# A change to a kernel

A Trainium2 kernel in raw Bass. Each change is traced through the code before it is run; then its result is given, and at the end why.

## The inputs

From the reference program:

~~~python
D_MODEL = 1024
BATCH = 1
SEQ = 128
DEPTH = 2
DEC_BATCH = 1
DEC_SEQ = 512
PAST_LEN = 128
GRID_W = 64
HEAD_DIM = 64
A_HEADS = 8
A_KV_HEADS = 2
B_HEADS = 8
NA_ROWS = 8
NA_COLS = 16
Q_BLOCK = 128
ROPE_THETA = 10000.0
D_INNER = 2 * D_MODEL
SSD_HEAD_DIM = 64
SSD_HEADS = D_INNER // SSD_HEAD_DIM
SSD_GROUPS = 4
SSD_STATE = 128
SSD_CONV = 5
SSD_CHUNK = 128
D_FF = 2816
N_MOD = 9
N_ATTN_LAYERS = (DEPTH + 1) // 2
N_SSD_LAYERS = DEPTH // 2
EPS = 1e-6
A_Q = A_HEADS * HEAD_DIM
A_KV = A_KV_HEADS * HEAD_DIM
B_W = B_HEADS * HEAD_DIM
ATTN_IN = A_Q + 2 * A_KV + 3 * B_W
ATTN_OUT = A_Q + B_W
SSD_BC = SSD_GROUPS * SSD_STATE
SSD_CONV_DIM = D_INNER + 2 * SSD_BC
SSD_IN = D_INNER + SSD_CONV_DIM + 2 * SSD_HEADS
kernel_name = "hybrid_flow_gqa_natten_ssd_macaron"
~~~

The reference program's inputs, by name, type and shape:

~~~text
x_prompt: float32 [1, 128, 1024]
x_sample: float32 [1, 512, 1024]
cache_attn_k: float32 [1, 1, 128, 2, 64]
cache_attn_v: float32 [1, 1, 128, 2, 64]
cache_na_k: float32 [1, 1, 128, 8, 64]
cache_na_v: float32 [1, 1, 128, 8, 64]
state_ssd_fwd: float32 [1, 1, 32, 64, 128]
state_ssd_bwd: float32 [1, 1, 32, 64, 128]
c: float32 [1, 1024]
c_ctx: float32 [1024]
w_mod: float32 [2, 1024, 9216]
b_mod: float32 [2, 9216]
norm_pre: float32 [2, 3, 1024]
norm_post: float32 [2, 3, 1024]
ffn_w_gate: float32 [2, 2, 1024, 2816]
ffn_w_up: float32 [2, 2, 1024, 2816]
ffn_w_down: float32 [2, 2, 2816, 1024]
attn_w_in: float32 [1, 1024, 2304]
attn_w_out: float32 [1, 1024, 1024]
attn_q_norm: float32 [1, 64]
attn_k_norm: float32 [1, 64]
na_rpb: float32 [1, 8, 15, 31]
ssd_w_in: float32 [1, 1024, 5184]
ssd_conv_w: float32 [1, 5, 3072]
ssd_conv_b: float32 [1, 3072]
ssd_dt_bias: float32 [1, 64]
ssd_a_log: float32 [1, 2, 32]
ssd_d: float32 [1, 32]
ssd_norm: float32 [1, 2048]
ssd_w_out: float32 [1, 2048, 1024]
~~~

## The kernel

This version passes the check below. Parts that the changes do not touch are left out, as marked.

~~~python
import concourse.bass as bass
from concourse import mybir
from contextlib import ExitStack
import numpy as np
F32 = mybir.dt.float32
F32R = mybir.dt.float32r
ACT = mybir.ActivationFunctionType
ALU = mybir.AluOpType
AXX = mybir.AxisListType.X
D = 1024
KD = D // 128
CTX, LAT = 128, 512
T = CTX + LAT
# ... lines 14 to 23 left out
BLK = T // 128
ZT, XT, BCT = 16, 16, 8
# ... lines 26 to 39 left out
def phases_of(s):
# ... lines 41 to 48 left out
    return [Phase("sz", s, AHEAD, KD, "F", "sz", freer="act"), Phase("sdt", s, 1, KD, "M", "sdt"),
            Phase("szB", s, ZT - AHEAD, KD, "M", "sz", AHEAD, freer="act"), Phase("sx", s, XT + BCT, KD, "M", "sx"),
            Phase("soutA", s, KD, KD, "M", "soutA"),
            Phase("soutB", s, KD, KD, "L", "soutB")]
def units_of(phases):
    units = []
    for p in phases:
# ... lines 56 to 63 left out
        else:
            order = [*range(XT, p.N), *range(XT)] if p.name == "sx" else range(p.N)
# ... lines 66 to 75 left out
        u.before = [tenant[b] for b in u.banks if b in tenant]
# ... lines 77 to 99 left out
GROUPS, GH = 4, 8
LATE = (4, 3, 2)
PREPASS = [(j, g) for g in range(GROUPS) for j in LATE]
ITEMS = [(j, g) for j in range(BLK) for g in range(GROUPS)]
STATES = [(j, g, 1) for j, g in PREPASS] + [(j, g, w) for j, g in ITEMS for w in ((0, 1) if j == 0 else (0,) if j < BLK - 1 else ())]
# ... lines 105 to 123 left out
        job.before = []
# ... lines 125 to 130 left out
def build(nc, d, subs):
# ... lines 132 to 147 left out
    with ctx:
# ... lines 149 to 190 left out
        vt = at("vt", [128, BLK, 128], 55296)
# ... lines 192 to 206 left out
        xs = at("xs", [128, XT + BCT, T], 0)
# ... lines 208 to 212 left out
        dtt = at("dtt", [128, BLK, 64], 83968)
        da = at("da", [128, BLK, 64], 85248)
        wdt = at("wdt", [128, 2, BLK, 32], 86528)
        cd = at("cd", [128, BLK, 64], 87808)
        dtr = at("dtr", [128, T], 89088)
        cw = at("cw", [128, 24, 6], 91648)
        svec = at("svec", [128, 2 * XT + 64 + 1], 92224)
        dvec, gvec, arow, dtb = svec[:, 0:XT], svec[:, XT:2 * XT], svec[:, 32:96], svec[:, 96:97]
# ... lines 221 to 226 left out
        ec = at("ec", [128, 2, BLK, 32], 89088)
        lndt = at("lndt", [128, BLK, 64], 90368)
        cols_a = mflat[:, 0:1280].rearrange("p (j r) -> p j r", j=BLK)
        cols_d = nbuf[:, T:3 * T].rearrange("p (j r) -> p j r", j=BLK)
# ... lines 231 to 252 left out
        P = ctx.enter_context(nc.psum_tensor("P", [128, 8, 512], F32))
# ... lines 254 to 347 left out
        cb_done = sem("cb_done")
        xw_done = sem("xw_done")
        s_sum = sem("s_sum")
        s_done = sem("s_done")
# ... lines 352 to 354 left out
        m_done = sem("m_done")
# ... lines 356 to 380 left out
        def chunk(j):
            return slice(128 * j, 128 * j + 128)
# ... lines 383 to 393 left out
        def y_bank(i):
            return 7 if ITEMS[i][0] == BLK - 1 and i % 2 else 6
# ... lines 396 to 434 left out
        def _(sp):
# ... lines 436 to 484 left out
            def ssd_states(p):
# ... lines 486 to 491 left out
                for i, (j, g) in enumerate(ITEMS):
                    if i >= 2:
                        sp.wait_ge(y_done, i - 1)
                    sp.dma_start(zin[:, i % 2, :, :], d["zspill"][4 * g:4 * g + 4][:, :, chunk(j)].rearrange("f p t -> p f t")).then_inc(z_back[i % 2], 16)
                    if 1 <= i <= GROUPS:
                        for w in range(2):
                            k = 2 * (i - 1) + w
                            sp.wait_ge(s_done, len(PREPASS) + k + 1)
                            sp.dma_start(d["s_ctx"][w][:, 512 * (i - 1):512 * i], so[:, k % 4, :]).then_inc(st_out[k % 4], 16)
                sp.wait_ge(y_done, len(ITEMS))
# ... lines 502 to 528 left out
        def _(pool):
# ... lines 530 to 537 left out
            def blocks(j, t):
                n = 2 * j + t
                if n == 0:
                    pool.wait_ge(rows_done, 2)
                    pool.wait_ge(unit_done, by_name["soutA", 4].u0)
                    pool.wait_ge(xs_done, XT + BCT + 2)
                if n >= 2:
                    pool.wait_ge(seg_done, 2 * (GROUPS * (j - 1) + 2 * t + 2))
                G.tensor_tensor(rk[t].rearrange("p (h l) -> p h l", h=GH), bc_mid(rk_rows[:, t, chunk(j)], GH), bc_last(hmask, 128),
# ... lines 547 to 551 left out
            def offs(i):
                pool.wait_ge(offm_done, i - GROUPS + 1)
                G.tensor_tensor(toff[:, i % 2, 0:512], toff[:, i % 2, 0:512], toff[:, i % 2, 512:1024], ALU.add).then_inc(off_sum, 1)
            def squares(i):
                j, g = ITEMS[i]
# ... lines 557 to 559 left out
                if g == 0:
                    G.tensor_tensor(ssq[:, chunk(j)], sq4[:, 0:128], sq4[:, 128:256], ALU.add).then_inc(g_add, 1)
                else:
# ... lines 563 to 565 left out
                    G.tensor_tensor(ssq[:, chunk(j)], ssq[:, chunk(j)], sq4[:, 0:128], ALU.add).then_inc(g_add, 1)
            def scan():
                blocks(0, 0)
                blocks(0, 1)
                for i in range(-1, len(ITEMS)):
                    nxt = i + 1
                    if nxt < len(ITEMS):
                        both(nxt, 0)
                        if ITEMS[nxt][0]:
# ... lines 575 to 578 left out
                    if nxt < len(ITEMS):
                        j, g = ITEMS[nxt]
                        if g % 2 and j + 1 < BLK:
                            blocks(j + 1, g // 2)
                squares(len(ITEMS) - 1)
# ... lines 584 to 607 left out
        def _(act):
# ... lines 609 to 735 left out
                load_bias(1)
                for i in range(len(jobs) + 1):
                    if i and jobs[i - 1].kind != "gl":
                        shares(jobs[i - 1])
                    if i < len(jobs):
                        exps(jobs[i])
                        if jobs[i].kind == "nl" and jobs[i].b == 3 and jobs[i].t < 2:
                            load_bias(jobs[i].t + 2)
                    if i:
                        turn(jobs[i - 1])
            def convolved(u):
                q, n = u.u - u.p.u0, u.n
                b = q % 2
                if n == 20:
                    for i in range(4):
                        act.wait_ge(z_out[i], 16 * len(z_units[i::4]))
                act.wait_ge(conv_done, q + 3)
                nc.scalar.activation(xs[:, n, 0:CTX], cv[:, b, 0:CTX], ACT.Silu)
                nc.scalar.activation(xs[:, n, CTX:T], cv[:, b, CTX + 4:T + 4], ACT.Silu).then_inc(xs_done, 1)
            def decays(m):
                A = nc.scalar.activation
                if m == 0:
                    act.wait_ge(sp_dve, 1)
                    A(ex[0:64, :], neg[0:64, :], ACT.Exp).then_inc(sp_act, 1)
                    act.wait_ge(sp_dve, 2)
                    A(sp_ln[0:64, :], up[0:64, :], ACT.Ln).then_inc(sp_act, 1)
                    act.wait_ge(ssd_in, 64)
                    A(arow, arow, ACT.Exp).then_inc(sp_act, 1)
                    nc.scalar.copy(identr, ident)
                    nc.scalar.copy(tmaskr, tmask)
                if m == 2:
                    act.wait_ge(dt_floor, 1)
                    A(lndt[:, :, :], lndt[:, :, :], ACT.Ln).then_inc(ln_done, 1)
                if m == 3:
                    act.wait_ge(dec_sum, 1)
                    A(wdt[:, :, :, :], P[:, 6, 0:320].rearrange("p (w j h) -> p w j h", w=2, j=BLK), ACT.Exp).then_inc(dec_exp, 1)
                    A(cd[:, :, :], P[:, 7, 0:320].rearrange("p (j h) -> p j h", j=BLK), ACT.Exp).then_inc(dec_exp, 1)
                if m == 4:
                    act.wait_ge(dec_sum, 2)
                    A(ec[:, :, :, :], P[:, 6, 0:320].rearrange("p (w j h) -> p w j h", w=2, j=BLK), ACT.Exp).then_inc(dec_exp, 1)
                if m in (5, 6):
                    act.wait_ge(rows_sum, m - 4)
                    if m == 6:
                        act.wait_ge(rows_done, 1)
                    nc.scalar.copy(hi_rows.bitcast(F32R), flat(3)[:, 0:T]).then_inc(rows_hi, 1)
            def scan():
                A = nc.scalar.activation
                act.wait_ge(xs_done, XT + BCT + 2)
                for g in range(GROUPS):
                    act.wait_ge(b_tr, g + 1)
                    if g:
                        act.wait_ge(s_sum, len(LATE) * g)
                    nc.scalar.copy(btok[:, 0:128 * len(LATE)], P[:, 5, 0:128 * len(LATE)]).then_inc(b_cp, 1)
                def tokens_of(j):
                    act.wait_ge(b_tr, GROUPS + j + 1)
                    act.wait_ge(s_sum, sum(1 for x in STATES[len(PREPASS):] if x[0] < j) + len(PREPASS))
                    nc.scalar.copy(btok[:, :], P[:, 7, :]).then_inc(b_cp, 1)
                def exps(i, hf):
                    act.wait_ge(seg_done, 2 * i + hf + 1)
                    if i >= 2:
                        act.wait_ge(diag_done, i - 1)
                    A(em[:, i % 2, 512 * hf:512 * hf + 512], P[:, 0, :], ACT.Exp).then_inc(e_done, 1)
                    if i or hf:
                        act.wait_ge(em_add, 2 * i + hf)
                    A(eb, P[:, 1, :], ACT.Exp).then_inc(e_done, 1)
                def square_y(i):
                    j, g = ITEMS[i]
                    act.wait_ge(y_done, i + 1)
                    if i:
                        act.wait_ge(g_add, i)
                    nc.scalar.square(sq4[:, :].rearrange("p (q l) -> p q l", q=4), xs[:, 4 * g:4 * g + 4, chunk(j)]).then_inc(g_sq, 1)
                for i in range(-1, len(ITEMS)):
                    nxt = i + 1
                    if nxt < len(ITEMS):
                        act.wait_ge(x_tr, len(PREPASS) + nxt + 1)
                        if nxt >= 2:
                            act.wait_ge(diag_done, nxt - 1)
                            act.wait_ge(xw_done, max(n for n, x in enumerate(STATES) if n >= len(PREPASS) and x[0:2] <= ITEMS[nxt - 2]) + 1)
                        nc.scalar.copy(xtok[:, nxt % 2, :], P[:, 2, :]).then_inc(x_cp, 1)
                        exps(nxt, 0)
# ... lines 816 to 824 stand in the diff
                    nc.scalar.copy((xh if f < KD else yh)[:, f % KD, :], xs[:, f, :]).then_inc(y_high, 1)
                for f in range(KD):
                    high_y(f)
                square_y(len(ITEMS) - 1)
                for f in range(KD, ZT):
                    high_y(f)
            for c in range(2):
                for q in range(2):
                    act.wait_ge(cond_spread, 2 * c + q + 1)
                    nc.scalar.activation(sc[c][:, 512 * q:512 * q + 512], P[:, 2 * c + q, :], ACT.Silu).then_inc(silu_c, 1)
                if c == 0:
                    act.wait_ge(cols_in, 16)
                    nc.scalar.activation(cond_cols[:, :, :], cond_cols[:, :, :], ACT.Silu).then_inc(cols_silu, 1)
            for h in range(2):
                act.wait_ge(x_in[h], 16)
                for k in range(KD):
                    square(PRE, 0, h, k)
            root(PRE, 0, 0)
            root(PRE, 0, 1)
            high(units[0])
            for q in range(2):
                act.wait_ge(scale_sum, 1)
                nc.scalar.copy(scale_rows[0:2, 512 * q:512 * q + 512], P[0:2, 4 + q, :]).then_inc(scale_cp, 1)
            high(units[1])
            for k in range(KD):
                shifted(0, 0, k)
                if k == KD - 3:
                    high(units[2])
            for u in units:
                p, s = u.p, u.p.s
                if 2 < u.u + 2 < len(units):
                    high(units[u.u + 2])
                where, i = u.place
                if p.name == "ain" and not where:
                    prepare(i - AHEAD)
                if where == "L0" and i:
                    post_square(s, 0, units[p.u0 + i - 1], i - 1)
                    post_factor(s, i - 1)
                if where == "L1":
                    window0(s, i, (p.name, s))
                if where == "F0" and not s and i in FIRST_NORMED:
                    shifted(0, 1, FIRST_NORMED[i])
                if where == "F0" and s:
                    last = phases_of(s - 1)[-1].name
                    window1(s, i, (last, s - 1))
                if s == 2 and p.name == "guA" and u.u == p.u0 + 2 * AHEAD:
                    act.wait_ge(sc_in, 32)
                    for c in range(2):
                        nc.scalar.activation(sc[c][:, :], sc[c][:, :], ACT.Silu).then_inc(silu_c, 1)
                if p.name in ("guA", "guB") and u.n % 2 == 0:
                    if u.event >= 2:
                        act.wait_ge(hh_done, u.event - 1)
                    act.wait_ge(unit_done, u.u + 1)
                    nc.scalar.activation(tokens(sg[:, u.event % 2, :], u), acc(u), ACT.Silu).then_inc(sg_done, 1)
                elif p.name == "sx":
                    q, n = u.u - p.u0, u.n
                    b = q % 2
                    act.wait_ge(unit_done, u.u + 1)
                    act.wait_ge(conv_done, q + 1)
                    nc.scalar.copy(pad[:, b, 2:2 + CTX], acc(u)[:, 0, 0:CTX])
                    nc.scalar.copy(pad[:, b, CTX + 6:C + 6], acc(u)[:, 0, CTX:C])
                    nc.scalar.copy(pad[:, b, C + 6:T + 6], acc(u)[:, 1, :]).then_inc(pad_done, 1)
                    if q:
                        convolved(units[u.u - 1])
                    if u.u == p.u1 - 1:
                        convolved(u)
                elif p.name in ("sz", "szB"):
                    if p.name == "szB":
                        decays(u.n)
                    i, n = z_units.index(u), p.w0 + u.n
                    if i >= 4:
                        act.wait_ge(z_out[i % 4], 16 * (i // 4))
                    act.wait_ge(ssd_in, 64)
                    act.wait_ge(unit_done, u.u + 1)
                    z = tokens(zb[:, i % 4, :], u)
                    nc.scalar.activation(z, acc(u), ACT.Silu).then_inc(freed["act"], len(u.hs))
                    act.wait_ge(freed["act"], u.freed)
                    nc.scalar.activation(z, z, ACT.Copy, scale=gvec[:, n:n + 1]).then_inc(z_scaled, 1)
                    act.wait_ge(z_scaled, i + 1)
                    c0, c1 = C * u.hs[0], C * u.hs[-1] + C
# ... lines 905 to 914 left out
        def _(dve):
# ... lines 916 to 984 left out
            def mod_tile(t):
# ... lines 986 to 992 left out
                products = first_products[:, :] if t < KD else nbuf[:, 0:D]
                for c in range(2):
                    if t == 0:
                        dve.wait_ge(silu_c, 2 * c + 2)
                    V.scalar_tensor_tensor(products if c == 0 else w, w, 1.0, sc[c][:, :], ALU.mult, ALU.mult,
# ... lines 998 to 1012 left out
            def prepare(i):
# ... lines 1014 to 1017 left out
                if i == 6:
                    dve.wait_ge(va_tr, 1)
                    V.tensor_copy(vt[:, :, :], flat(3)[:, 0:T].rearrange("p (b c) -> p b c", b=BLK)).then_inc(at_free, 1)
# ... lines 1021 to 1073 left out
            def decays(m):
# ... lines 1075 to 1095 left out
                    me(V.tensor_tensor(ng, ng, e, ALU.mult))
                    me.wait()
                    me(V.tensor_tensor(v, ng, mx, ALU.add))
                    me.wait()
                    V.memset(tick[:, 0:1], 0.0).then_inc(sp_dve, 1)
                if m == 2:
                    dve.wait_ge(dt_tr, 1)
                    me(V.tensor_copy(dtt[:, :, :], P[:, 7, 0:320].rearrange("p (j h) -> p j h", j=BLK)))
                    me.wait()
                    V.tensor_scalar(lndt[:, :, :], dtt[:, :, :], 1e-37, None, ALU.max).then_inc(dt_floor, 1)
                    dve.wait_ge(sp_act, 3)
                    V.scalar_tensor_tensor(da[:, :, :], dtt[:, :, :], -1.0, bc_mid(arow, BLK), ALU.mult, ALU.mult).then_inc(da_done, 1)
                    dve.wait_ge(da_done, 1)
                    me(V.memset(cols_d, 0.0))
                    me.wait()
                if m == 3:
                    dve.wait_ge(ln_done, 1)
                    for src, dst in ((da, cols_a), (lndt, cols_d)):
                        rows = dst.rearrange("p j (g w k h) -> p j g w k h", g=GROUPS, w=2, k=4)
                        heads = src[:, :, :].rearrange("p j (w g h) -> p j w g h", w=2, g=GROUPS)
                        for w in range(2):
                            for k in range(4):
                                if src is da or k >= 2:
                                    ins = V.tensor_scalar(rows[:, :, :, w, k, :], heads[:, :, w, :, :],
                                                          -1.0 if src is da and k >= 2 else 1.0, None, ALU.mult)
                    ins.then_inc(cols_done, 1)
                    dve.wait_ge(dec_exp, 2)
                    for w in range(2):
                        ins = V.tensor_tensor(wdt[:, w, :, :], wdt[:, w, :, :], dtt[:, :, 32 * w:32 * w + 32], ALU.mult)
                    ins.then_inc(wdt_done, 1)
                if m in (5, 6):
                    t = m - 5
                    rows, hi = rk_rows[:, t, :], hi_rows
                    dve.wait_ge(rows_hi, t + 1)
                    me(V.tensor_scalar(rows, flat(3)[:, 0:T], kmask[:, 0:1], None, ALU.mult))
                    me.wait()
                    me(V.scalar_tensor_tensor(rows, hi, kmask[:, 1:2], rows, ALU.mult, ALU.add))
                    me.wait()
                    me(V.tensor_scalar(lk[:, t, :], rows, kmask[:, 2:3], kmask[:, 3:4], ALU.mult, ALU.add))
                    me.wait()
                    V.tensor_scalar(rows, rows, kmask[:, 3:4], kmask[:, 2:3], ALU.mult, ALU.add).then_inc(rows_done, 1)
            def scan():
                heads = lambda ap: ap.rearrange("p (h q) -> p h q", h=GH)
                def weighted(n, src):
                    j, g, w = STATES[n]
                    if n >= 2:
                        dve.wait_ge(s_sum, n - 1)
                    V.tensor_tensor(heads(xw[:, n % 2, :]), heads(src), bc_last(wdt[:, w, j, GH * g:GH * g + GH], HD),
                                    ALU.mult).then_inc(xw_done, 1)
                def take(n):
                    j, g, w = STATES[n]
                    cols = slice(512 * g, 512 * g + 512)
                    dve.wait_ge(s_sum, n + 1)
                    if j == 0:
                        k = n - len(PREPASS)
                        if k >= 4:
                            dve.wait_ge(st_out[k % 4], 16)
                        V.tensor_copy(so[:, k % 4, :], P[:, 4 if n % 2 else 7, :]).then_inc(s_done, 1)
                        return
                    decay = bc_last(cd[:, j, 32 * w + GH * g:32 * w + GH * g + GH], HD)
                    if w == 0:
                        src = dst = sf[:, cols]
                        bank = 7
                    else:
                        src, dst = sbw[:, j - 1, cols], sbw[:, j - 2, cols]
                        bank = 4 if n % 2 else 7
                    dve.wait_ge(s_done, n) if n else None
                    me(V.tensor_tensor(heads(dst), heads(src), decay, ALU.mult))
                    me.wait()
                    V.tensor_tensor(dst, dst, P[:, bank, :], ALU.add).then_inc(s_done, 1)
                dve.wait_ge(lo_done, by_name["soutA", 4].u0 + 2)
                dve.wait_ge(wdt_done, 1)
                for q in range(len(PREPASS) + 1):
                    if q < len(PREPASS):
                        dve.wait_ge(x_tr, q + 1)
                        weighted(q, P[:, 6 if q % 2 else 2, :])
                    if q:
                        if q == 1:
                            dve.wait_ge(st_in, 32)
                        take(q - 1)
                def products(i, hf):
                    j, g = ITEMS[i]
                    dve.wait_ge(em_add, 2 * i + hf + 1)
                    dve.wait_ge(cb_done, j + 1)
                    m = em[:, i % 2, 512 * hf:512 * hf + 512].rearrange("p (h l) -> p h l", h=4)
                    V.tensor_tensor(m, m, bc_mid(P[:, 3, 128 * g:128 * g + 128], 4), ALU.mult).then_inc(m_done, 1)
                def take_y(i):
                    j, g = ITEMS[i]
                    dve.wait_ge(diag_done, i + 1)
                    for q in range(4):
                        y = xs[:, 4 * g + q, chunk(j)]
                        ins = V.scalar_tensor_tensor(y, y, dvec[:, 4 * g + q:4 * g + q + 1], P[:, y_bank(i), 128 * q:128 * q + 128], ALU.mult, ALU.add)
                    ins.then_inc(y_evac, 1)
                    dve.wait_ge(y_evac, i + 1)
                    dve.wait_ge(z_back[i % 2], 16 * (i // 2 + 1))
                    y = xs[:, 4 * g:4 * g + 4, chunk(j)]
                    V.tensor_tensor(y, y, zin[:, i % 2, :, :], ALU.mult).then_inc(y_done, 1)
                def takes(i):
                    for n, x in enumerate(STATES):
                        if n >= len(PREPASS) and x[0:2] == ITEMS[i]:
                            if x[0]:
                                dve.wait_ge(off_done, i - GROUPS + 1)
                            take(n)
                def low_y(f):
                    h, l = (xh, xl) if f < KD else (yh, yl)
                    k = f % KD
                    dve.wait_ge(y_high, f + 1)
                    if f >= KD:
                        dve.wait_ge(y_split, f - KD + 1)
                    V.tensor_tensor(l[:, k, :], xs[:, f, :], h[:, k, :].bitcast(F32), ALU.subtract).then_inc(y_split, 1)
                for i in range(-1, len(ITEMS)):
                    nxt = i + 1
                    if 0 <= i < GROUPS:
                        takes(i)
                    if nxt < len(ITEMS):
                        j, g = ITEMS[nxt]
                        if j:
                            if nxt < GROUPS + 2:
                                for k in range(2):
                                    dve.wait_ge(st_out[2 * (nxt % 2) + k], 32)
                            if nxt >= GROUPS + 2:
                                dve.wait_ge(diag_done, nxt - 1)
                            dve.wait_ge(off_done, nxt - GROUPS + 1)
                            V.tensor_tensor(toff[:, nxt % 2, :].rearrange("p (w h q) -> p w h q", w=2, h=GH),
                                            P[:, 4:6, :].rearrange("p w (h q) -> p w h q", h=GH),
                                            ec[:, :, j, GH * g:GH * g + GH].rearrange("p w (h o) -> p w h o", o=1).to_broadcast([128, 2, GH, HD]),
                                            ALU.mult).then_inc(offm_done, 1)
                        products(nxt, 0)
                        for n, x in enumerate(STATES):
                            if n >= len(PREPASS) and x[0:2] == (j, g):
                                dve.wait_ge(x_cp, nxt + 1)
                                weighted(n, xtok[:, nxt % 2, :])
                        products(nxt, 1)
                    if i >= GROUPS:
                        takes(i)
                    if i == len(ITEMS) - 1:
                        for f in range(KD):
                            low_y(f)
                    if i >= 0:
                        take_y(i)
                for f in range(KD, ZT):
                    low_y(f)
            def gated_floor():
                dve.wait_ge(g_tot, 1)
                V.tensor_scalar(ey[:, :, :], P[:, 6:8, 0:C], EPS / (128 * ZT), EPS * EPS,
                                ALU.mult, ALU.add).then_inc(g_eps, 1)
            for t in range(KD - 1):
                mod_tile(t)
            low(units[0])
            mod_tile(KD - 1)
            low(units[1])
            dve.wait_ge(in_sem, 16 * 4)
            for h in range(2):
                dve.wait_ge(x_in[h], 16)
            def with_bias(lo, n):
                dve.wait_ge(mod_mac, made(lo + n))
                me(V.tensor_tensor(mod[:, lo:lo + n, :], mod[:, lo:lo + n, :], bmod[:, lo:lo + n, :], ALU.add))
                me.wait()
            def pre_factor(s):
                m0 = SHIFT[s]
                if s:
                    with_bias(m0, 2 * KD)
                else:
                    with_bias(0, KD)
                    dve.wait_ge(scale_tr, 1)
                    me(V.tensor_tensor(mod[:, KD:2 * KD, :], P[:, 3, 0:2 * KD].rearrange("p (t c) -> p t c", c=2), bmod[:, KD:2 * KD, :], ALU.add))
                    me.wait()
# ... lines 1263 to 1371 left out
        def _(pe):
# ... lines 1373 to 1401 left out
            def first_units(us):
                for u in us:
                    pe.wait_ge(lo_done, u.u + 1)
                for k in range(KD):
                    pe.wait_ge(xn_ready[0], k + 1)
                    for u in us:
                        ins = products(u, k, xh, xl)
                        if k == KD - 1:
                            ins.then_inc(unit_done, 1)
            def products(u, k, rh, rl):
                for w, m in ((wh, rh), (wh, rl), (wl, rh)):
                    for i, h in enumerate(u.hs):
                        ins = nc.tensor.matmul(P[:, u.banks[i], 0:C], w[:, u.u % SPLITS, k * 128:(k + 1) * 128],
                                               m[:, k, C * h:C * h + C],
                                               start=(k == 0 and w is wh and m is rh),
                                               stop=(k == u.p.nk - 1 and w is wl))
                return ins
            def unit(u):
# ... lines 1420 to 1424 left out
                for k in range(p.nk):
# ... lines 1426 to 1450 left out
                    ins = products(u, k, rh, rl)
# ... lines 1452 to 1533 left out
            def prepare(i, tenth, s):
# ... lines 1535 to 1538 left out
                    if i:
                        pe.wait_ge(at_free, i)
                    else:
                        pe.wait_ge(xn_ready[1], KD * (s + 1))
                    pe.wait_ge(hq_sq, i + 1)
                    for b in range(2):
                        ins = nc.tensor.matmul(P[:, 6 + b, 0:C], hones, sqb[:, i % 2, b * C:(b + 1) * C], start=True, stop=True)
                    ins.then_inc(hq_sum, 1)
                if tenth == 0 and i == 6:
                    pe.wait_ge(at_free, 5)
                    for b in range(BLK):
                        ins = nc.tensor.transpose(flat(3)[:, 128 * b:128 * b + 128], pt[:, 5, 128 * b:128 * b + 128], ident)
                    ins.then_inc(va_tr, 1)
            mm = nc.tensor.matmul
            def decays(place, s):
                if place == (2, 0):
                    pe.wait_ge(sp_dve, 3)
                    pe.wait_ge(xn_ready[1], KD * (s + 1))
                    for j in range(BLK):
                        ins = nc.tensor.transpose(P[:, 7, 64 * j:64 * j + 64], dtr[0:64, chunk(j)], ident[0:64, 0:64])
                    ins.then_inc(dt_tr, 1)
                if place == (3, 0):
                    pe.wait_ge(da_done, 1)
                    for w in range(2):
                        mm(P[:, 6, 160 * w:160 * w + 160].rearrange("p (j h) -> p j h", j=BLK), tri[:, 2 + w, :],
                           da[:, :, 32 * w:32 * w + 32], start=True, stop=True)
                    mm(P[:, 7, 0:320], ones[:, :], da[:, :, :].rearrange("p j h -> p (j h)"), start=True, stop=True).then_inc(dec_sum, 1)
                if place == (4, 0):
                    pe.wait_ge(dec_exp, 2)
                    for w in range(2):
                        ins = mm(P[:, 6, 160 * w:160 * w + 160].rearrange("p (j h) -> p j h", j=BLK), tri[:, w, :],
                                 da[:, :, 32 * w:32 * w + 32], start=True, stop=True)
                    ins.then_inc(dec_sum, 1)
                if place in ((5, 0), (6, 5)):
                    t = place[0] - 5
                    pe.wait_ge(cols_done, 1)
                    if t == 0:
                        pe.wait_ge(dec_exp, 3)
                    else:
                        pe.wait_ge(rows_done, 1)
                    for j in range(BLK):
                        for r in range(4):
                            c = 128 * t + 32 * r
                            rows = flat(3)[32 * r:32 * r + 32, chunk(j)]
                            mm(rows, cols_d[:, j, c:c + 32], ident, start=True, stop=False)
                            ins = mm(rows, cols_a[:, j, c:c + 32], tri[:, r % 2, :], start=False, stop=True)
                    ins.then_inc(rows_sum, 1)
            def scan(last):
                pe.wait_ge(freed["dve"], last.freed)
                pe.wait_ge(rows_done, 2)
                def turn_x(j, g, bank):
                    for q in range(4):
                        ins = nc.tensor.transpose(P[:, bank, 128 * q:128 * q + 128], xs[:, 4 * g + q, chunk(j)], ident)
                    ins.then_inc(x_tr, 1)
                def turn_b(j, bank):
                    for g in range(GROUPS):
                        ins = nc.tensor.transpose(P[:, bank, 128 * g:128 * g + 128], xs[:, XT + g, chunk(j)], ident)
                    ins.then_inc(b_tr, 1)
                def state(n, bank):
                    j, g, w = STATES[n]
                    pe.wait_ge(xw_done, n + 1)
                    c = LATE.index(j) if n < len(PREPASS) else g
                    mm(P[:, bank, :], btok[:, 128 * c:128 * c + 128], xw[:, n % 2, :], start=True, stop=True).then_inc(s_sum, 1)
                def turn_late(g):
                    for c, j in enumerate(LATE):
                        ins = nc.tensor.transpose(P[:, 5, 128 * c:128 * c + 128], xs[:, XT + g, chunk(j)], ident)
                    ins.then_inc(b_tr, 1)
                for q in range(len(PREPASS) + 1):
                    if q < len(PREPASS):
                        j, g = PREPASS[q]
                        pe.wait_ge(xs_done, BCT + 4 * g + 4 + 2)
                        if q >= 2:
                            pe.wait_ge(xw_done, q - 1)
                        turn_x(j, g, 6 if q % 2 else 2)
                        if q == 0:
                            turn_late(0)
                    if q:
                        pe.wait_ge(b_cp, (q - 1) // len(LATE) + 1)
                        if q >= 3:
                            pe.wait_ge(s_done, q - 2)
                        state(q - 1, 7 if q % 2 else 4)
                        if q % len(LATE) == 0 and q < len(PREPASS):
                            turn_late(PREPASS[q][1])
                def products(j):
                    if j:
                        pe.wait_ge(m_done, 2 * GROUPS * j)
                    for g in range(GROUPS):
                        ins = mm(P[:, 3, 128 * g:128 * g + 128], xs[:, XT + g, chunk(j)], xs[:, XT + 4 + g, chunk(j)], start=True, stop=True)
                    ins.then_inc(cb_done, 1)
                def segments(i, hf):
                    j, g = ITEMS[i]
                    t = g // 2
                    pe.wait_ge(rk_done, 2 * j + t + 1)
                    if i or hf:
                        pe.wait_ge(e_done, 2 * (2 * i + hf))
                    for w in range(2):
                        r = 64 * (g % 2) + 32 * w
                        mm(P[:, w, :], lk[r:r + 32, t, chunk(j)], rk[t][r:r + 32, 512 * hf:512 * hf + 512], start=True, stop=False)
                    for w in range(2):
                        ins = mm(P[:, w, :].rearrange("p (h l) -> p h l", h=4), identr, bc_mid(tmaskr[:, w, :], 4),
                                 start=False, stop=True)
                    ins.then_inc(seg_done, 1)
                def states_of(i):
                    j, g = ITEMS[i]
                    for n, x in enumerate(STATES):
                        if n >= len(PREPASS) and x[0:2] == (j, g):
                            pe.wait_ge(b_cp, GROUPS + j + 1)
                            pe.wait_ge(s_done, n - 1 if j == 0 else n)
                            state(n, 4 if j == 0 and n % 2 else 7)
                for i in range(-1, len(ITEMS)):
                    nxt = i + 1
                    if 0 <= i < GROUPS:
                        states_of(i)
                    if nxt < len(ITEMS):
                        j, g = ITEMS[nxt]
                        if nxt == 0:
                            pe.wait_ge(xw_done, len(PREPASS))
# ... lines 1656 to 1663 stand in the diff
                                pe.wait_ge(s_done, len(PREPASS) + 2 * GROUPS)
                            else:
                                pe.wait_ge(offm_done, nxt - GROUPS)
                            pe.wait_ge(st_in, 32)
                            if j >= 2:
                                pe.wait_ge(s_done, nxt + GROUPS + len(PREPASS) - 3)
                            for w in range(2):
# ... lines 1671 to 1681 stand in the diff
                            pe.wait_ge(y_evac, i - 1 if y_bank(i) != y_bank(i - 1) and i >= 2 else i)
                        if j:
                            pe.wait_ge(off_sum, i - GROUPS + 1)
                        for q in range(4):
                            pair = [(P[64 * v:64 * v + 64, y_bank(i), 128 * q:128 * q + 128], 2 * q + v) for v in range(2)]
                            for out, h in pair:
                                ins = mm(out, xtok[:, i % 2, 64 * h:64 * h + 64], em[:, i % 2, 128 * h:128 * h + 128], start=True, stop=(j == 0))
                            if j:
# ... lines 1690 to 1699 stand in the diff
                    ins = mm(P[:, 6 + h, 0:C], ones[:, :], ssq[:, C * h:C * h + C], start=True, stop=True)
                ins.then_inc(g_tot, 1)
            def scale(k):
                pe.wait_ge(scale_in[k], 16)
                for b in range(2):
                    ins = mm(P[0:2, 4 + b, :], cond_cols[:, k, :], wscale[:, k, 512 * b:512 * b + 512], start=(k == 0), stop=(k == KD - 1))
                if k == KD - 1:
                    ins.then_inc(scale_sum, 1)
            pe.wait_ge(rows_in, 16)
            for q in range(4):
                mm(P[:, q, :], ones[0:1, :], cond_rows[0:1, 512 * q:512 * q + 512], start=True, stop=True).then_inc(cond_spread, 1)
            pe.wait_ge(cols_silu, 1)
            scale(0)
            for h in range(2):
                for k in range(KD):
                    total(PRE, 0, h, k)
                scale(h + 1)
            for k in range(3, KD):
                scale(k)
            pe.wait_ge(scale_cp, 2)
            pe.wait_ge(in_sem, 16 * 4)
            pe.wait_ge(silu_c, 4)
            for t in range(KD):
                ins = mm(P[:, 3, 2 * t:2 * t + 2], scale_rows[0:2, 128 * t:128 * t + 128], ident[0:2, 0:2], start=True, stop=True)
            ins.then_inc(scale_tr, 1)
            first_units(units[0:2])
            for u in units:
                if u.u >= 2:
                    unit(u)
                if u.p.name == "ain" and u.u == u.p.u1 - 1:
                    attention(u.p)
                if u.p.name == "sx" and u.u == u.p.u1 - 1:
                    scan(u)
            total(POST, last_sub, 1, KD - 1)
def constants():
    i = np.arange(128)
    rot = np.zeros((128, 128), np.float32)
    for o in range(0, 128, 32):
        for q in range(16):
            rot[o + 16 + q, o + q] = -1.0
            rot[o + q, o + 16 + q] = 1.0
    return np.concatenate([np.eye(128), (i[:, None] // 64 == i[None] // 64), rot], 1).astype(np.float32)
def rotary_tables():
    t = np.arange(LAT, dtype=np.int32)
    inv = (1.0 / (np.float32(10000.0) ** (np.arange(16, dtype=np.float32) / np.float32(16)))).astype(np.float32)
    f = np.arange(128)
    pos = np.where((f[:, None] % 64) < 32, t[None] // 64, t[None] % 64).astype(np.float32)
    ang = (pos * inv[f % 16][:, None]).astype(np.float32)
    return np.stack([np.cos(ang), np.sin(ang)], 1).astype(np.float32)
def neighbourhood_tables(rpb):
    r, c = np.arange(8), np.arange(16)
    out = np.full((HEADS, 16, 8, 3, 32, 8), NEG, np.float32)
    for w, (q0, k0) in enumerate(((0, 0), (16, 8), (48, 32))):
        first = np.clip(q0 + c - 8, 0, 48)
        for i in range(16):
            for j in range(32):
                if first[i] <= k0 + j < first[i] + 16:
                    dc = k0 + j - q0 - i + 15
                    out[:, i, :, w, j, :] = rpb[:, r[None, :] - r[:, None] + 7, dc]
    return out.reshape(4, 2, 128, 3, 256).transpose(0, 2, 1, 3, 4).reshape(4, 128, 6 * 256)
def kernel(**inp):
    import concourse.bacc as bacc
    from concourse.bass_utils import run_bass_kernel_spmd as run
    subs = SUBS
    nc = bacc.Bacc("TRN2", target_bir_lowering=False, num_devices=1, dynamic_dma_scratch_size=1024)
    arrays, d = {}, {}
    def put(name, a):
        a = np.ascontiguousarray(a)
        arrays[name + "_d"] = a
        d[name] = nc.dram_tensor(name + "_d", a.shape, F32, kind="ExternalInput").ap()
    I = {k: np.asarray(v) for k, v in inp.items()}
    def feat(a):
        return a.T.reshape(-1, 128, a.shape[0]).transpose(1, 0, 2)
    def units(w):
        K, N = w.shape
        return w.reshape(K // 128, 128, N // 128, 128).transpose(2, 1, 0, 3).reshape(N // 128, 128, K)
    put("x", feat(np.concatenate([I["x_prompt"][0], I["x_sample"][0]])))
    put("cond_cols", feat(np.stack([I["c_ctx"], I["c"][0]])))
    put("cond_rows", np.stack([I["c_ctx"], I["c"][0]]).reshape(1, 2 * D))
    put("wscale", I["w_mod"][0][:, D:2 * D].reshape(KD, 128, D))
# ... lines 1780 to 1802 left out
    cdim = 128 * (XT + BCT)
# ... lines 1804 to 1809 left out
    put("cw", conv.reshape(6, XT + BCT, 128).transpose(2, 1, 0))
    per_tile = lambda a: a.reshape(XT, 128).T
# ... lines 1812 to 1834 left out
~~~

## The check

Each version is built for the chip and then run in the instruction-level simulator with its race detector on. The run must end, and the outputs must be finite and agree with the reference within bounds. A version can fail by a data race, a semaphore race, a deadlock, NaN or inf, wrong values, a read of memory that it has not written, or a refusal by the build. The simulator fills memory that was never written with NaN and refuses most reads of bytes that still belong to an earlier tile.

## Change 1, to the kernel above

~~~diff
--- before.py
+++ after.py
@@ -816,9 +816,11 @@
                     if i >= 1:
                         square_y(i - 1)
                     if nxt < len(ITEMS):
+                        if i > 0 and ITEMS[i][1] == 0 and ITEMS[i][0] < BLK - 1:
+                            tokens_of(ITEMS[i][0])
                         exps(nxt, 1)
-                        if ITEMS[nxt][1] == 0 and ITEMS[nxt][0] < BLK - 1:
-                            tokens_of(ITEMS[nxt][0])
+                        if nxt == 0:
+                            tokens_of(0)
                 def high_y(f):
                     act.wait_ge(y_done, GROUPS * (BLK - 1) + f // 4 + 1)
                     act.wait_ge(off_done, len(ITEMS) - GROUPS)
@@ -1656,8 +1658,8 @@
                         else:
                             pe.wait_ge(x_cp, nxt)
                         turn_x(j, g, 2)
-                        if g == 0:
-                            products(j)
+                        if nxt == 0:
+                            products(0)
                         segments(nxt, 0)
                         if j:
                             if nxt == GROUPS:
@@ -1671,11 +1673,17 @@
                                 ins = mm(P[:, 4 + w, :], xs[:, XT + 4 + g, chunk(j)], (sf if w == 0 else sbw[:, j - 1, :])[:, 512 * g:512 * g + 512],
                                          start=True, stop=True)
                             ins.then_inc(off_done, 1)
+                        if i > 0 and ITEMS[i][1] == 0 and ITEMS[i][0] < BLK - 1:
+                            j = ITEMS[i][0]
+                            pe.wait_ge(s_done, len(PREPASS) + sum(1 for x in STATES[len(PREPASS):] if x[0] < j))
+                            turn_b(j, 7)
                         segments(nxt, 1)
                     if i >= 0:
                         j, g = ITEMS[i]
                         if j:
                             states_of(i)
+                        if nxt < len(ITEMS) and ITEMS[nxt][1] == 0:
+                            products(ITEMS[nxt][0])
                         pe.wait_ge(m_done, 2 * i + 2)
                         pe.wait_ge(x_cp, i + 1)
                         if i:
@@ -1690,10 +1698,9 @@
                                 for out, h in pair:
                                     ins = mm(out, toff[:, i % 2, 64 * h:64 * h + 64], ident, start=False, stop=True)
                         ins.then_inc(diag_done, 1)
-                    if nxt < len(ITEMS) and ITEMS[nxt][1] == 0 and ITEMS[nxt][0] < BLK - 1:
-                        j = ITEMS[nxt][0]
-                        pe.wait_ge(s_done, len(PREPASS) + sum(1 for x in STATES[len(PREPASS):] if x[0] < j))
-                        turn_b(j, 7)
+                    if nxt == 0:
+                        pe.wait_ge(s_done, len(PREPASS))
+                        turn_b(0, 7)
             def gated_totals():
                 pe.wait_ge(g_add, len(ITEMS))
                 for h in range(2):
~~~

### Trace

1. Hunks in diff order.
 - ACT `scan`: `tokens_of(j)` (reads PSUM bank 7, writes `btok`, waits `b_tr` and `s_sum`, increments `b_cp`) moves for j = 1, 2, 3 to the iteration with i = 4j, before `exps(nxt, 1)`. For j = 0 it stays after `exps(0, 1)`.
 - PE: `products(j)` (writes bank 3, waits `m_done`, increments `cb_done`) stays in its place only for nxt = 0.
 - PE: `turn_b(j, 7)` with its `s_done` wait goes before `segments(nxt, 1)` when i = 4, 8, 12. `products(ITEMS[nxt][0])` goes after `states_of(i)` and before the `m_done` wait when nxt = 4, 8, 12, 16.
 - PE: the trailing `turn_b` remains only for nxt = 0.

2. Constants. BLK = 5, so there are 20 ITEMS. PREPASS has 12 entries. STATES has 12, then 8 for j = 0 (n = 12..19), then 4 each for j = 1 (20..23), j = 2 (24..27), j = 3 (28..31).

3. Does the start stay the same? At i = -1, nxt = 0, PE issues `turn_x`, `products(0)`, `segments(0,0)`, `segments(0,1)`, then `wait_ge(s_done, 12)` and `turn_b(0, 7)`. The old count was 12 + 0. On ACT the clause `i > 0` is false, and `tokens_of(0)` follows `exps(0,1)`. It waits `b_tr` 5, which is four `turn_late` plus this one. Same start as before.

4. Does every block get exactly one `products` and one `turn_b`? `products`: 0 at nxt = 0, then 1..4 at i = 3, 7, 11, 15; at i = 19 the guard `nxt < len(ITEMS)` blocks it. `turn_b`: 0, then 1..3 at i = 4, 8, 12; i = 16 has j = 4 and is excluded. The order is rising, so `GROUPS + j + 1` in `b_tr` and `b_cp`, and `j + 1` in `cb_done`, name the right event. Each of these three semaphores still has a single incrementing engine.

5. Variable reuse: the new `j = ITEMS[i][0]` overwrites the j of nxt. Afterwards come `segments(nxt, 1)`, which derives its own j, and `j, g = ITEMS[i]`. The off matmuls that use nxt's j are earlier. Inside the i half, `products(ITEMS[nxt][0])` has its own parameter, so `stop=(j == 0)` still sees item i. Nothing leaks.

6. First boundary, i = 3, nxt = 4. Can the later `products(1)` starve someone PE waits for first? PE: `states_of(3)`, turn_x(4), `segments(4,0)`, `s_done` 20, off(4), `segments(4,1)` waiting `e_done` 18, then `products(1)` waiting `m_done` 8.
 - `s_done` 20 comes from DVE `takes(3)`, at the head of its i = 3 iteration, before `products(4,0)` waits `cb_done` 2.
 - `e_done` 18 needs `exps(4,0)`: `seg_done` 9, `diag_done` 3, and `em_add` 8 for `eb`. None of these needs `cb_done` 2. The Pool bodies are partly left out; the printed waits on `em_add` do not lead back to bank 3.
 - `m_done` 8 is DVE `products(3,1)`, of the previous iteration. It is also exactly the following wait, 2·3 + 2 = 8, so it adds no new dependency.
 The path ends without a cycle.

7. Next, i = 4, nxt = 5. ACT: xtok copy, `exps(5,0)`, `square_y(3)`, `tokens_of(1)`, `exps(5,1)`. PE: turn_x(5), `segments(5,0)` with `e_done` 20, off(5) with `offm_done` 1, `s_done` 20, `turn_b(1,7)`, `segments(5,1)` with `e_done` 22, `states_of(4)` with `b_cp` 6.
 - ACT in `tokens_of(1)` needs `b_tr` 6 and `s_sum` 20. Before that transpose PE needs from ACT only `x_cp` 5 and `e_done` 20, i.e. the xtok copy of item 4 and `exps(4,1)`, one iteration back.
 - `e_done` 22 is `exps(5,0)`, which ACT issues before `tokens_of`.
 - `square_y(3)` needs `y_done` 4: DVE `take_y(3)` after `products(4,1)`, needing `cb_done` 2 and `diag_done` 4, both issued by PE at i = 3.
 - `b_cp` 6 is four prepass copies, `tokens_of(0)` and `tokens_of(1)`.
 ACT and PE cross without waiting on each other.

8. Middle trip, i = 7 and 8. The question is whether `s_done` 24, now in the middle of i = 8, depends on later PE work. State 23 (item 7) goes out in `states_of(7)` at i = 7, needing `xw_done` 24 (DVE i = 6), `b_cp` 6 and `s_done` 23 (`takes(6)`, end of DVE i = 6). Then `products(2)` waits `m_done` 16, from DVE i = 6.
 DVE i = 7 does toff(8), `products(8,0)` with `cb_done` 3, `weighted(24)` with `s_sum` 23, `products(8,1)`, then `takes(7)`, giving `s_done` 24. `products(8,1)` needs `em_add` 18, thus `exps(8,1)` and `segments(8,1)`, all of i = 7. So PE's wait for `s_done` 24 at i = 8 rests only on work fed by PE up to i = 7.
 After that `exps(9,1)` sits behind `tokens_of(2)`, which waits `s_sum` 24 and `b_tr` 7. DVE `products(9,1)` at i = 8 waits on that, but `takes(7)` is already past.

9. Last trips. i = 12: `s_done` 28 and `s_sum` 28 come from states 24..27, whose last one, item 11, is issued at PE i = 11 and taken at DVE i = 11 after `products(12,·)`; these need `cb_done` 4, issued at i = 11. i = 15: `products(4)` waits `m_done` 32 = 2·15 + 2. `states_of(15)` sits before it and needs `b_cp` 8, the fourth token copy, made at i = 12.

10. Data hazards on bank 3. Writers: `products(j)`; readers: DVE products of block j-1. The wait 8j covers all of these reads, and DVE's `cb_done` j + 1 stops block j reading old scores. The Trainium skill calls concurrent use of one bank and quadrant by two engines a collision; here `pe.wait_ge(m_done, 2 * GROUPS * j)` excludes it.

11. Data hazards on bank 7. Before `turn_b(j,7)`: every take of states below j is complete through `s_done` 20, 24, 28. Between `turn_b` and ACT's copy PE writes banks 0 and 1 only, then `states_of(i)` waits `b_cp` before touching bank 7. The diagonal of item i uses bank 6 for j below 4. For item 17, the first on bank 7, the wait is `y_evac` 16, which on DVE follows `takes(15)`. No overlap remains.

12. `btok`: `tokens_of(j)` overwrites it only after `s_sum` 20, 24 or 28, so all matmuls reading the previous block's tokens have completed. The new readers wait `b_cp`. xs rows XT and up, read by transpose and `products`, are not written by `take_y`, which stays in rows 0..15.

13. Did the old positions order something else? `seg_done` for nxt formerly followed `products(j)` on PE; its printed users are `exps` and Pool `blocks`, which touch banks 0 and 1, `em` and `rk`, not bank 3. DVE's reading of bank 3 has its own semaphore. The same holds for `diag_done` and `turn_b`: bank 7's reader waits on `b_tr`. All matmul and transpose operands are unchanged, so legality and space do not move.

14. Weighing: no fault found. The riskiest new access is the mid-iteration `turn_b(j, 7)` with ACT's copy placed ahead of `exps(nxt, 1)`; it is closed by `pe.wait_ge(s_done, len(PREPASS) + ...)` before and `pe.wait_ge(b_cp, GROUPS + j + 1)` after. The left-out Pool lines are the residual risk. The forecast is a pass.

Verdict before the run: it passes the check (chance of passing: 92 in 100).

### Result

The version passed the check. It also gave the right result on a Trainium2 chip.

## Why change 1 passed

A near version failed with a data race:

~~~text
PsumBankConflict: PSUM bank conflict (core 0): DVE READ(P) and the earlier PE WRITE(P) both use PSUM bank 3, partitions 0-31, and nothing orders them: the earlier instruction is PE instruction #13774 and engine DVE is only synchronized with PE instructions through #13763.
Prior Instruction I-26935 :  PE Matmult out=[dt.float32@P_set+1664:[[4096, 128], [1, 128]]] in=[dt.float32@xs_75_set+13440:[[15360, 128], [1, 128]], dt.float32@xs_75_set+10880:[[15360, 128], [1, 128]]] start_tensor_calc=True stop_tensor_calc=True tile_size=(128, 128) tile_position=(0, 0)  update:S[cb_done]++1
[cut]
~~~

From that version to this one:

~~~diff
--- before.py
+++ after.py
@@ -1179,5 +1179,5 @@
                     j, g = ITEMS[i]
                     dve.wait_ge(em_add, 2 * i + hf + 1)
-                    dve.wait_ge(cb_done, i + 1)
+                    dve.wait_ge(cb_done, j + 1)
                     m = em[:, i % 2, 512 * hf:512 * hf + 512].rearrange("p (h l) -> p h l", h=4)
                     V.tensor_tensor(m, m, bc_mid(P[:, 3, 128 * g:128 * g + 128], 4), ALU.mult).then_inc(m_done, 1)
@@ -1622,9 +1622,10 @@
                         if q % len(LATE) == 0 and q < len(PREPASS):
                             turn_late(PREPASS[q][1])
-                def products(i):
-                    j, g = ITEMS[i]
+                def products(j):
                     if j:
-                        pe.wait_ge(m_done, 2 * (i - GROUPS + 1))
-                    mm(P[:, 3, 128 * g:128 * g + 128], xs[:, XT + g, chunk(j)], xs[:, XT + 4 + g, chunk(j)], start=True, stop=True).then_inc(cb_done, 1)
+                        pe.wait_ge(m_done, 2 * GROUPS * j)
+                    for g in range(GROUPS):
+                        ins = mm(P[:, 3, 128 * g:128 * g + 128], xs[:, XT + g, chunk(j)], xs[:, XT + 4 + g, chunk(j)], start=True, stop=True)
+                    ins.then_inc(cb_done, 1)
                 def segments(i, hf):
                     j, g = ITEMS[i]
@@ -1658,5 +1659,6 @@
                             pe.wait_ge(x_cp, nxt)
                         turn_x(j, g, 2)
-                        products(nxt)
+                        if nxt == 0:
+                            products(0)
                         segments(nxt, 0)
                         if j:
@@ -1681,4 +1683,6 @@
                         if j:
                             states_of(i)
+                        if nxt < len(ITEMS) and ITEMS[nxt][1] == 0:
+                            products(ITEMS[nxt][0])
                         pe.wait_ge(m_done, 2 * i + 2)
                         pe.wait_ge(x_cp, i + 1)
~~~

Bank 3 was the easiest place to break: PE writes the scores there and DVE `products` reads them.

In the near version each item wrote one 128-column slice in its own `products(nxt)`, and DVE waited `cb_done` `i + 1`. The write in the message is at 1664 = 3·512 + 128, so bank 3, g = 1. Its operands start at 13440 = 21·640 and 10880 = 17·640, rows `XT + 4 + 1` and `XT + 1`, chunk 0. That is item 1, and for j = 0 `products` held no `m_done` wait. The printed part of the message names the reader's engine but not its instruction; likely it is DVE on item 0, whose `cb_done` 1 came before that write. The columns differ, but the bank is shared.

Here all four slices are written in one go, only the last matmul increments `cb_done`, and DVE waits `j + 1`: no read of block j starts before its four writes complete. Before the next block, `pe.wait_ge(m_done, 2 * GROUPS * j)` waits for all 8j earlier reads. At i = 3 that is 8, the value of the following `pe.wait_ge(m_done, 2 * i + 2)`, so the moved call adds no wait beyond that one.

The deciding rule is in the PSUM skill page and the message: two engines in one bank and quadrant must be ordered, whatever the columns. The near version on a chip: not run.

The trace in hindsight. The forecast was right. Step 10 decides it, with the `m_done` wait between blocks and `cb_done` `j + 1` within a block; step 6 shows that the later `products(1)` adds no wait beyond `m_done` 8. Step 14 names `turn_b` on bank 7 as the riskiest access, while the near version broke on bank 3, which step 10 had closed. Step 6 rested on left-out Pool lines, and step 14 says so; the run ended without deadlock, which settles that doubt for the simulator, and the chip gave the right result too.

To carry over. When a PE write of a PSUM bank moves relative to its DVE readers, check both directions for the whole bank in the quadrants that both touch: readers must wait for the last write there, and the next write for the last read, even if the columns differ.
